# A change to a kernel

A Trainium2 kernel in Tile. Each change is traced through the code before it is run; then its result is given, and at the end why.

## The inputs

From the reference program:

~~~python
D_MODEL = 1024
BATCH = 1
SEQ = 512
DEPTH = 1
D_MIX = D_MODEL
HEAD_DIM = 64
SB_HEADS = 8
SB_WIDTH = SB_HEADS * HEAD_DIM
SG_HEADS = 8
SG_WIDTH = SG_HEADS * HEAD_DIM
D_IN = 3 * SB_WIDTH + 2 * SG_WIDTH
CHUNK = 128
Q_BLOCK = 128
N_GROUPS = 4
EXPERTS_PER_GROUP = 8
TOP_K = 2
D_EXPERT = 512
EPS = 1e-6
kernel_name = "hymba_style_stickbreak_sgmlp_hiermoe"
_drawn_inputs = setup_inputs
def setup_inputs(seed: int = 0) -> dict:
    key = jax.random.key(seed)
    ks = jax.random.split(key, 20)
    f32 = jnp.float32
    nrm = lambda k, shape, s: jax.random.normal(k, shape, f32) * s
    gain = lambda k, shape: 1.0 + 0.02 * jax.random.normal(k, shape, f32)
    L, G, E = DEPTH, N_GROUPS, EXPERTS_PER_GROUP
    return {
        "x": jax.random.normal(ks[0], (BATCH, SEQ, D_MODEL), f32),
        "attn_norm_g": gain(ks[1], (L, D_MODEL)),
        "w_in": nrm(ks[2], (L, D_MODEL, D_IN), D_MODEL ** -0.5),
        "sg_norm_g": gain(ks[3], (L, SG_WIDTH)),
        "w_spatial": nrm(ks[4], (L, SG_HEADS, CHUNK, CHUNK), CHUNK ** -0.5),
        "b_spatial": gain(ks[5], (L, SG_HEADS, CHUNK)),
        "sb_out_norm_g": gain(ks[6], (L, SB_WIDTH)),
        "sg_out_norm_g": gain(ks[7], (L, SG_WIDTH)),
        "w_out": nrm(ks[8], (L, D_MIX, D_MODEL), D_MIX ** -0.5),
        "ffn_norm_g": gain(ks[9], (L, D_MODEL)),
        "w_router_group": nrm(ks[10], (L, D_MODEL, G), D_MODEL ** -0.5),
        "b_router_group": nrm(ks[11], (L, G), 0.01),
        "w_router_expert": nrm(ks[12], (L, G, D_MODEL, E), D_MODEL ** -0.5),
        "b_router_expert": nrm(ks[13], (L, G, E), 0.01),
        "w_gate": nrm(ks[14], (L, G, E, D_MODEL, D_EXPERT), D_MODEL ** -0.5),
        "w_up": nrm(ks[15], (L, G, E, D_MODEL, D_EXPERT), D_MODEL ** -0.5),
        "w_down": nrm(ks[16], (L, G, E, D_EXPERT, D_MODEL), D_EXPERT ** -0.5),
        "final_norm_g": gain(ks[17], (D_MODEL,)),
    }
def setup_inputs(seed=0):
    import zlib
    import numpy as np
    out = dict(_drawn_inputs(seed))
    spreads = {}
    factors = {'sg_norm_g': 5.018,
     'b_spatial': 3.899,
     'sb_out_norm_g': 3.166,
     'sg_out_norm_g': 4.167,
     'ffn_norm_g': 3.012,
     'b_router_group': 4.4,
     'b_router_expert': 4.963,
     'final_norm_g': 2.876}
    for name, (base, spread) in spreads.items():
        noise = np.random.default_rng([zlib.crc32(name.encode()), seed]).standard_normal(out[name].shape)
        drawn = base * np.exp(spread * noise) if base else spread * noise
        out[name] = __import__('jax').numpy.asarray(drawn.astype(out[name].dtype))
    for name, factor in factors.items():
        out[name] = (out[name] * factor).astype(out[name].dtype)
    return out
~~~

## The kernel

This version passes the check below. Parts that the changes do not touch are left out, as marked.

~~~python
from contextlib import ExitStack
import concourse.bass as bass
import concourse.tile as tile
from concourse import mybir
from concourse.masks import make_identity
from concourse._compat import with_exitstack
F32 = mybir.dt.float32
F32R = mybir.dt.float32r
BF = mybir.dt.bfloat16
I32 = mybir.dt.int32
AF = mybir.ActivationFunctionType
OP = mybir.AluOpType
AX = mybir.AxisListType
ET = mybir.EngineType
PS = bass.MemoryType.PSUM
DR = bass.MemoryType.DRAM
P = 128
T = 512
NCH = 4
D = 1024
KD = 8
NH = 8
E = 32
F = 512
EPS = 1e-6
BIG = 1.0e30
SLOTS = 96
SL0 = 48
SL2 = 64
SL1 = SLOTS - SL0
R0 = SLOTS - SL2
PAD = 4096.0
NRB = 2
BUSY = (4, 2, 2, 6)
WARM = 10
LAG = 0
LEAD = 6
LEADT = 10
RPOOL = (1, 3)
PROG = ("qA aA qB f6 aB f2 tA hA lA tB sA f4 uA f2 x IA jA HB lB f1 mA eA f3 sB uB f3 x IB jB mB eB f5 x V f1",
        "qA aA qB aB f4 tA hA lA tB sA x f6 uA f4 IA jA HB lB mA eA f2 sB uB f2 IB jB mB eB f1 x V f2",
        "qA aA qB aB f4 tA hA lA tB sA x f6 uA f4 IA jA HB lB mA eA f2 sB uB f2 IB jB mB eB f1 x V f2",
        "w8 qA aA qB aB f4 tA hA lA tB sA x f6 uA f4 IA jA HB lB mA eA f2 sB uB f2 IB jB mB eB G f2 x V")
F1 = 7
NP = 2
E0 = 0
GUU = (0, 1)
NRC = 0
NSB = 8
NYB = 3
CB = 1
EV = (0, 1)
SPL = (0, 0, 1, 1, 2, 3, 4, 5, 5, 6, 7, 8, 9, 9, 9, 9, 9, 9)
POOLP = ((0, 2), (0, 2), (0,))
@with_exitstack
def layer_kernel(ctx, tc, xr, xT, gT, w_inT, w_inR, sgg, wsT, bsp, sbg, sog, w_out, ffp, ffg, wr, br,
                 w_gate, w_up, w_down, fing, out, dbg=None):
    nc = tc.nc
    dma = nc.sync.dma_start
    def bcast(ap2d, cols):
        return bass.AP(tensor=ap2d.tensor, offset=ap2d.offset, ap=[[0, P], [1, cols]])
    per = ctx.enter_context(tc.tile_pool(name="per", bufs=1))
    split = ctx.enter_context(tc.tile_pool(name="split", bufs=NSB))
    splits = [split] * NSB
    ringa = ctx.enter_context(tc.tile_pool(name="ringa", bufs=2))
    dram = ctx.enter_context(tc.tile_pool(name="dram", bufs=1, space=DR))
    h = per.tile([P, NCH, D], F32, name="h")
    xn_d = dram.tile([T, D], F32, name="xn_d")
    def raw_tile(name, pool=None):
        return (pool or ringa).tile([P, 4096], F32, tag="raw", name=name)
    def next_split():
        splits.append(splits.pop(0))
        return splits[-1]
    def more_splits(n, name, at):
        pool = ctx.enter_context(tc.tile_pool(name=name, bufs=n, side="right"))
        splits[at:at] = [pool] * n
    def split_piece(src, name, pool=False, at=None, later=None):
        if at is None:
            hi, lo = (next_split().tile(list(src.shape), F32R, tag="hi", name=f"{i}_{name}") for i in ("hi", "lo"))
        else:
            hi, lo = (at[0].tile(list(src.shape), F32R, tag=t_, bufs=at[1], name=f"{t_}_{name}")
                      for t_ in ("yh", "yl"))
        nc.scalar.copy(hi, src)
        def low(*i):
            (nc.gpsimd if pool else nc.vector).tensor_tensor(lo[:, *i], src[:, *i], hi[:, *i].bitcast(F32),
                                                             op=OP.subtract)
        if later is None:
            low()
        else:
            later.append(low)
        return hi, lo
    def mm3(ps, l, r, first, last):
        (lh, ll), (rh, rl) = l, r
        nc.tensor.matmul(ps, lh, rh, start=first, stop=False)
        nc.tensor.matmul(ps, lh, rl, start=False, stop=False)
        nc.tensor.matmul(ps, ll, rh, start=False, stop=last)
    fea_s, feb_s, xtp = ExitStack(), ExitStack(), ExitStack()
    fea = fea_s.enter_context(tc.tile_pool(name="fea", bufs=1))
    fec = fea_s.enter_context(tc.tile_pool(name="fec", bufs=1))
    feb = feb_s.enter_context(tc.tile_pool(name="feb", bufs=1))
    xt = xtp.enter_context(tc.tile_pool(name="xtp", bufs=1, side="right")).tile([P, KD, T], F32, name="xt")
    gTs = per.tile([P, KD], F32, name="gTs")
    wqk = [raw_tile("wqk0").rearrange("p (b k c) -> p b k c", b=4, k=KD), None, None]
    wrow = [None, None]
    def load_wT(t_, i):
        dma(wqk[t_][:, i], w_inT[:, t_ * 4 + i])
    begin = ExitStack()
    begin.enter_context(tc.manual_schedule())
    def load_wR(i):
        wrow[i] = raw_tile(f"wr{i}").rearrange("p (k c) -> p k c", k=KD)
        for k in range(0, KD, 2):
            dma(wrow[i][:, k:k + 2], w_inR[:, i, k:k + 2])
    dma(gTs, gT)
    for k in range(KD):
        if k % 2 == 0:
            for i in range(2):
                dma(wqk[0][:, i, k:k + 2], w_inT[:, i, k:k + 2])
        dma(xt[:, k], xT[:, k])
    load_wR(0)
    for c in range(NCH):
        dma(h[:, c], xr[c * P:(c + 1) * P])
    load_wT(0, 2)
    load_wT(0, 3)
    nc.scalar.preload_act_table_set("natural_log_exp_and_others")
    identf = per.tile([P, P], F32, name="identf")
    make_identity(nc, identf)
    jp = feb.tile([P, P], I32, name="jp")
    nc.gpsimd.iota(jp, pattern=[[1, P]], base=0, channel_multiplier=-1)
    mhalf = per.tile([P, NCH], F32, name="mhalf")
    nc.gpsimd.memset(mhalf, -0.5)
    slotf = per.tile([P, P], F32, name="slotf")
    nc.gpsimd.iota(slotf, pattern=[[1, P]], base=0, channel_multiplier=0, allow_small_or_imprecise_dtypes=True)
    second = per.tile([P, 1], F32, name="second")
    sec = feb.tile([P, P], F32, name="sec")
    nc.gpsimd.iota(sec, pattern=[[1, SL2], [0, 2]], base=R0, channel_multiplier=0,
                   allow_small_or_imprecise_dtypes=True)
    tlocf = per.tile([P, 1], F32, name="tlocf")
    nc.gpsimd.iota(tlocf, pattern=[[0, 1]], base=0, channel_multiplier=1, allow_small_or_imprecise_dtypes=True)
    codes = per.tile([P, NCH], F32, name="codes")
    nc.gpsimd.iota(codes, pattern=[[1, NCH]], base=-32, channel_multiplier=0, allow_small_or_imprecise_dtypes=True)
    tokc = per.tile([P, NCH], F32, name="tokc")
    nc.gpsimd.iota(tokc, pattern=[[P, NCH]], base=-int(PAD), channel_multiplier=1, allow_small_or_imprecise_dtypes=True)
    desc = per.tile([P, 32], F32, name="desc")
    nc.gpsimd.iota(desc, pattern=[[-1, 32]], base=32, channel_multiplier=0, allow_small_or_imprecise_dtypes=True)
    def rsqrt(dst, ms, n, add=EPS):
        nc.vector.tensor_scalar(ms, ms, add, None, op0=OP.add)
        nc.gpsimd.tensor_tensor(dst, ms, mhalf[:, :n], op=OP.pow)
    attp, zps = ExitStack(), ExitStack()
    mp = attp.enter_context(tc.tile_pool(name="mp", bufs=2, space=PS))
    zp = zps.enter_context(tc.tile_pool(name="zp", bufs=2, space=PS))
    def busy(pool, tag, n):
        ps = pool.tile([P, 512], F32, tag=tag, name="idle")
        for _ in range(n):
            nc.tensor.matmul(ps[:, :P], identf, identf, start=True, stop=True)
    xhi = fea.tile([P, KD, T], F32R, tag="mh", name="xhi")
    xlo = fea.tile([P, KD, T], F32R, tag="ml", name="xlo")
    def split_T(t_, i, pool=False):
        return split_piece(wqk[t_][:, i], f"w{t_}_{i}", pool)
    def split_pairs(i):
        hi, lo = (next_split().tile([P, KD, P], F32R, tag="hi", name=f"{n}_w0_{i}") for n in ("hi", "lo"))
        def pair(k):
            ks, src = slice(k, k + 2), wqk[0][:, i, k:k + 2]
            nc.scalar.copy(hi[:, ks], src)
            nc.vector.tensor_tensor(lo[:, ks], src, hi[:, ks].bitcast(F32), op=OP.subtract)
        return (hi, lo), pair
    (wq0, wq0_pair), (wk0, wk0_pair) = split_pairs(0), split_pairs(1)
    busy(mp, "mm", WARM)
    zq = zp.tile([P, 3, T], F32, tag="z", name="zq")
    for k in range(KD + LAG):
        if k < KD and k % 2 == 0:
            wq0_pair(k)
            wk0_pair(k)
        if k < KD:
            nc.scalar.activation(xhi[:, k], xt[:, k], AF.Copy, scale=gTs[:, k:k + 1])
            nc.vector.scalar_tensor_tensor(xlo[:, k], xt[:, k], gTs[:, k:k + 1], xhi[:, k].bitcast(F32),
                                           op0=OP.mult, op1=OP.subtract)
            mm3(zq[:, 0], (wq0[0][:, k], wq0[1][:, k]), (xhi[:, k], xlo[:, k]), k == 0, k == KD - 1)
        if k >= LAG:
            kk = k - LAG
            mm3(zq[:, 1], (wk0[0][:, kk], wk0[1][:, kk]), (xhi[:, kk], xlo[:, kk]), kk == 0, kk == KD - 1)
    nc.vector.scalar_tensor_tensor(sec, sec, 1.0, identf, op0=OP.mult, op1=OP.mult, accum_out=second)
    nc.vector.tensor_tensor(second, second, tlocf, op=OP.subtract)
    identb = feb.tile([P, P], BF, name="identb")
    nc.vector.tensor_copy(identb, identf)
    ucum = feb.tile([P, P], F32R, name="ucum")
    nc.vector.tensor_scalar(ucum, jp, 0.0, -1.0, op0=OP.is_le, op1=OP.mult)
    mones = feb.tile([P, P], F32R, name="mones")
    nc.vector.tensor_scalar(mones, jp, 0.0, -1.0, op0=OP.mult, op1=OP.add)
    cmask = feb.tile([P, P], BF, name="cmask")
    nc.vector.tensor_scalar(cmask, jp, 0.0, -BIG, op0=OP.is_le, op1=OP.mult)
    sggs = per.tile([P, NCH], F32, name="sggs")
    sbgs = per.tile([P, NCH], F32, name="sbgs")
    sogs = per.tile([P, NCH], F32, name="sogs")
    for t_, s_ in ((sggs, sgg), (sbgs, sbg), (sogs, sog)):
        dma(t_, s_)
    ms1 = per.tile([P, NCH], F32, name="ms1")
    rs1 = per.tile([P, NCH], F32, name="rs1")
    vgn = feb.tile([P, NCH, 512], F32, name="vgn")
    uT = feb.tile([P, NCH, T], F32, name="uT")
    sbT = feb.tile([P, NCH, T], F32, name="sbT")
    rsB = feb.tile([P, T], F32, name="rsB")
    xtp.close()
    att = ExitStack()
    ap_ = att.enter_context(tc.tile_pool(name="ap", bufs=1, side="right"))
    vr = ap_.tile([P, NCH, 512], F32, name="vr")
    steps, needs, at_step = [], [], [0]
    def add_T(t_, i, evac, lead, pool=False):
        cell, base = {}, len(steps)
        needs.append((base - lead, lambda: cell.update(w=split_T(t_, i, pool))))
        def step(k):
            if k == 0:
                cell["ps"] = mp.tile([P, T], F32, tag="mm", name=f"pT{t_}_{i}")
            w, wl = cell["w"]
            mm3(cell["ps"], (w[:, k], wl[:, k]), (xhi[:, k], xlo[:, k]), k == 0, k == KD - 1)
            if k == KD - 1:
                evac(cell["ps"])
        steps.extend((step, k) for k in range(KD))
    def add_R(i, evac, order, lead, pool):
        cell, base, seen = {}, len(steps), set()
        def split_R(j):
            cell[j] = split_piece(wrow[i][:, 2 * j:2 * j + 2], f"w{i}_{j}", j in pool)
        def step(c, k):
            if k == 0:
                cell["ps", c] = mp.tile([P, 512], F32, tag="mm", name=f"pR{i}_{c}")
            ps, ts_ = cell["ps", c], slice(c * P, (c + 1) * P)
            hi, lo = cell[k // 2]
            mm3(ps, (xhi[:, k, ts_], xlo[:, k, ts_]), (hi[:, k % 2], lo[:, k % 2]), k == 0, k == KD - 1)
            if k == KD - 1:
                evac(c, ps)
        for n, (c, k) in enumerate(order):
            if k // 2 not in seen:
                seen.add(k // 2)
                needs.append((base + n - lead, lambda j=k // 2: split_R(j)))
            steps.append((step, c, k))
    def ahead_of(n):
        while needs and needs[0][0] <= at_step[0] + n:
            needs.pop(0)[1]()
    def fill(n):
        for _ in range(n):
            ahead_of(0)
            f_, *a = steps[at_step[0]]
            at_step[0] += 1
            f_(*a)
    OFF = {0: 0, 1: 512, 3: 896, 2: 1024}
    ZW = 1280
    st, QK = {}, {}
    def evac_qk(hp, nm, ps, scale):
        t = ap_.tile([P, T], F32, tag="qk", bufs=2, name=f"{nm}{hp}")
        nc.vector.scalar_tensor_tensor(t, ps, scale, rsB, op0=OP.mult, op1=OP.mult)
        evacs.append(lambda: parts_qk(hp, nm, t))
    def parts_qk(hp, nm, t):
        st_ = ap_.tile([P, 2, T], F32R, tag=nm + "s", name=f"{nm}s{hp}")
        lo = ap_.tile([P, T], F32R, tag=nm + "l", name=f"{nm}l{hp}") if nm == "q" else None
        halves = slice(0, 64), slice(64, P)
        for r in range(2):
            own, other = halves[r], halves[1 - r]
            nc.scalar.copy(st_[own, r], t[own])
            if nm == "q":
                nc.scalar.copy(st_[other, r], t[own])
            nc.vector.tensor_tensor(st_[other, r] if lo is None else lo[own], t[own], st_[own, r].bitcast(F32),
                                    op=OP.subtract)
        QK[hp, nm] = (st_, lo)
    evacs = []
    def late_evacs():
        while evacs:
            evacs.pop(0)()
    def row_scales():
        for c in range(NCH):
            if c % 2 == 0:
                nc.scalar.activation(vgn[:, 2:4].rearrange("p a b -> p (a b)"), h[:, c], AF.Square,
                                     scale=1.0 / 32.0, accum_out=ms1[:, c:c + 1])
            else:
                nc.vector.scalar_tensor_tensor(vgn[:, 0:2].rearrange("p a b -> p (a b)"), h[:, c], 1.0 / 1024.0,
                                               h[:, c], op0=OP.mult, op1=OP.mult, accum_out=ms1[:, c:c + 1])
        rsqrt(rs1, ms1, NCH)
    def row_scales_T():
        for c in range(NCH):
            nc.tensor.transpose(zq[:, 2, c * P:(c + 1) * P], rs1[:, c:c + 1].to_broadcast([P, P]), identf)
        nc.scalar.copy(rsB, zq[:, 2])
    def att_qk(hd):
        hp, r0 = hd // 2, (hd % 2) * 64
        z = zp.tile([P, 1536], F32, tag="z", name=f"z{hd}")
        (qs, ql), (ks_, _) = QK[hp, "q"], QK[hp, "k"]
        rs_ = slice(r0, r0 + 64)
        for c in range(NCH):
            zc = z[:, OFF[c]:OFF[c] + T - c * P]
            ks = slice(c * P, (c + 1) * P)
            nc.tensor.matmul(zc, ks_[:, hd % 2, ks], qs[:, hd % 2, c * P:], start=c != 3, stop=False,
                             skip_group_check=True)
            nc.tensor.matmul(zc, ks_[rs_, hd % 2, ks], ql[rs_, c * P:], start=False, stop=False,
                             skip_group_check=True)
            nc.tensor.matmul(z[:, OFF[c]:OFF[c] + P], identb, cmask, start=False, stop=True, skip_group_check=True)
        st[hd] = {"z": z, "t": ap_.tile([P, ZW], F32, tag="t", bufs=2, name=f"t{hd}")}
    def att_act(hd):
        z, t = st[hd]["z"][:, :ZW], st[hd]["t"]
        nc.scalar.activation(t, z, AF.Abs)
        nc.scalar.activation(t, t, AF.Exp, scale=-1.0)
        nc.scalar.activation(t, t, AF.Ln, bias=1.0)
    def att_s(hd):
        z, t = st[hd]["z"][:, :ZW], st[hd]["t"]
        nc.vector.scalar_tensor_tensor(t, z, 0.0, t, op0=OP.max, op1=OP.add)
    def att_hi(hd, nm, copy):
        src = st[hd]["t"][:, 0 if nm == "s" else 512:]
        hi = st[hd][nm + "h"] = ap_.tile(list(src.shape), F32R, tag=nm + "h", name=f"{nm}h{hd}")
        copy(hi, src)
    def att_lo(hd, nm):
        src, hi = st[hd]["t"][:, 0 if nm == "s" else 512:], st[hd][nm + "h"]
        lo = st[hd][nm + "l"] = ap_.tile(list(src.shape), F32R, tag=nm + "l", name=f"{nm}l{hd}")
        nc.vector.tensor_tensor(lo, src, hi.bitcast(F32), op=OP.subtract)
    def att_sum(hd):
        t = st[hd]["t"]
        for a, b, n in ((OFF[2] + P, OFF[3], P), (OFF[1] + P, OFF[2], 2 * P)):
            nc.vector.tensor_tensor(t[:, a:a + n], t[:, a:a + n], t[:, b:b + n], op=OP.add)
    def att_cum(hd, lhs, nm, shift):
        z = st[hd]["z"]
        for x in (st[hd][nm + "h"], st[hd][nm + "l"]):
            for c in range(NCH - shift):
                w = T - (c + shift) * P
                src, dst = OFF[c + shift] - shift * 512, OFF[c] + shift * P
                nc.tensor.matmul(z[:, dst:dst + w], lhs, x[:, src:src + w], start=False, stop=False,
                                 skip_group_check=True)
    def att_exp(hd):
        nc.scalar.activation(st[hd]["t"], st[hd]["z"][:, :ZW], AF.Exp)
    def att_av(hp):
        for c in range(NCH):
            o, w = OFF[c], T - c * P
            for r in range(2):
                hd = 2 * hp + r
                nc.tensor.matmul(st[hd]["z"][r * 64:r * 64 + 64, c * P:512], vr[:, c, hd * 64:(hd + 1) * 64],
                                 st[hd]["t"][:, o:o + w], start=c == 0, stop=c == NCH - 1, skip_group_check=True)
        for r in range(2):
            nc.vector.tensor_copy(sbT[r * 64:r * 64 + 64, hp], st[2 * hp + r]["z"][r * 64:r * 64 + 64, :512])
    sqs, rsb = {}, {}
    def branch_sq(b, src, hp):
        if hp == 0:
            sqs[b] = feb.tile([P, T], F32, name=f"sq{b}")
            nc.scalar.activation(sqs[b], src[:, hp], AF.Square)
        else:
            t = feb.tile([P, T], F32, tag="sqt", bufs=2, name=f"sqt{b}_{hp}")
            nc.scalar.activation(t, src[:, hp], AF.Square)
            nc.gpsimd.tensor_tensor(sqs[b], sqs[b], t, op=OP.add)
    def branch_split(b, src, g, hp):
        nc.scalar.activation(mh[:, b * 4 + hp], src[:, hp], AF.Copy, scale=g[:, hp:hp + 1])
        nc.vector.scalar_tensor_tensor(ml[:, b * 4 + hp], src[:, hp], g[:, hp:hp + 1],
                                       mh[:, b * 4 + hp].bitcast(F32), op0=OP.mult, op1=OP.subtract)
    def branch_scale(b):
        pm = mp.tile([P, T], F32, tag="mm", name=f"pm{b}")
        for c in range(NCH):
            nc.tensor.matmul(pm[:, c:c + 1], sqs[b][:, c * P:(c + 1) * P], meanc, start=True, stop=True,
                             skip_group_check=True)
        msb = per.tile([P, NCH], F32, name=f"msb{b}")
        nc.vector.tensor_copy(msb, pm[:, :NCH])
        rsb[b] = per.tile([P, NCH], F32, name=f"rb{b}")
        rsqrt(rsb[b], msb, NCH)
    meanc = per.tile([P, 1], F32, name="meanc")
    nc.vector.memset(meanc, 1.0 / 512.0)
    wst = feb.tile([P, NH, P], F32, name="wst")
    bB = feb.tile([P, NCH, P], F32, name="bB")
    msv = per.tile([P, NCH], F32, name="msv")
    rsv = per.tile([P, NCH], F32, name="rsv")
    held = []
    def ev_vg(c, ps):
        if held is None:
            gelu_vg(c, ps)
        else:
            held.append(lambda: gelu_vg(c, ps))
    def gelu_vg(c, ps):
        nc.scalar.activation(vgn[:, c], ps, AF.Gelu_apprx_tanh, scale=rs1[:, c:c + 1])
        sq_ = feb.tile([P, T], F32, tag="sqt", bufs=2, name=f"sqv{c}")
        nc.scalar.activation(sq_, vgn[:, c], AF.Square, scale=512.0 ** -0.5, accum_out=msv[:, c:c + 1])
        rsqrt(rsv[:, c:c + 1], msv[:, c:c + 1], 1)
        nc.vector.tensor_scalar(vgn[:, c], vgn[:, c], rsv[:, c:c + 1], None, op0=OP.mult)
    def ev_u(hp, ps):
        nc.vector.tensor_tensor(uT[:, hp], ps, rsB, op=OP.mult)
        f_ = lambda: nc.scalar.activation(uT[:, hp], uT[:, hp], AF.Gelu_apprx_tanh)
        if held is None:
            f_()
        else:
            held.append(f_)
    def load_qk(t_):
        wqk[t_] = raw_tile(f"wqk{t_}").rearrange("p (b k c) -> p b k c", b=4, k=KD)
        for i in range(4):
            load_wT(t_, i)
    wo, PW = [None, None], {}
    def load_wo(b):
        wo[b] = raw_tile(f"wo{b}").rearrange("p (k c) -> p k c", k=NCH)
        for n in range(2):
            dma(wo[b][:, :, n * 512:(n + 1) * 512], w_out[b][:, :, n * 512:(n + 1) * 512])
    def split_wo(b, n, i):
        src = wo[b][:, 2 * i:2 * i + 2, n * 512:(n + 1) * 512]
        PW.setdefault((b, n), []).append(split_piece(src, f"o{b}_{n}_{i}"))
    def also(f_, *a):
        needs.append((needs[-1][0], lambda: f_(*a)))
    add_R(0, lambda c, ps: nc.scalar.activation(vr[:, c], ps, AF.Copy, scale=rs1[:, c:c + 1]),
          [(c, k) for j in range(4) for c in (0, 1) for k in (2 * j, 2 * j + 1)]
          + [(c, k) for c in (2, 3) for k in range(KD)], LEAD, RPOOL)
    also(load_wR, 1)
    for hp in range(1, NCH):
        for j, (nm, scale) in enumerate((("q", 0.125), ("k", 1.0))):
            add_T(hp // 2, 2 * (hp % 2) + j, lambda ps, hp=hp, nm=nm, scale=scale: evac_qk(hp, nm, ps, scale),
                  LEAD if (hp, j) == (1, 0) else LEADT, True)
        if hp % 2:
            also(load_qk, hp // 2 + 1)
    for hp in (0, 1):
        add_T(2, hp, lambda ps, hp=hp: ev_u(hp, ps), LEADT, True)
    add_R(1, ev_vg, [(c, k) for c in range(NCH) for k in range(KD)], LEAD, RPOOL)
    also(load_wo, 0)
    for hp in (2, 3):
        add_T(2, hp, lambda ps, hp=hp: ev_u(hp, ps), LEAD if hp == 2 else LEADT, True)
    also(load_wo, 1)
    fill(12)
    row_scales()
    fill(2)
    row_scales_T()
    evac_qk(0, "q", zq[:, 0], 0.125)
    evac_qk(0, "k", zq[:, 1], 1.0)
    fill(2)
    late_evacs()
    fill(F1)
    def both(hp):
        att_av(hp)
        branch_sq(0, sbT, hp)
    ops = {"q": att_qk, "a": att_act, "t": att_s, "s": att_sum, "e": att_exp,
           "h": lambda hd: att_hi(hd, "s", nc.vector.tensor_copy), "H": lambda hd: att_hi(hd, "s", nc.scalar.copy),
           "i": lambda hd: att_hi(hd, "n", nc.vector.tensor_copy), "I": lambda hd: att_hi(hd, "n", nc.scalar.copy),
           "l": lambda hd: att_lo(hd, "s"), "j": lambda hd: att_lo(hd, "n"),
           "u": lambda hd: att_cum(hd, ucum, "s", 0), "m": lambda hd: att_cum(hd, mones, "n", 1)}
    for hp in range(NCH):
        for x in PROG[hp].split():
            if x[0] == "f":
                fill(int(x[1:]))
            elif x == "x":
                late_evacs()
            elif x == "V":
                both(hp)
            elif x[0] == "w":
                ahead_of(int(x[1:]))
            elif x == "G":
                nc.scalar.preload_act_table_set("gelu_apprx_tanh_and_others")
                held, now = None, held
                for f_ in now:
                    f_()
            else:
                ops[x[0]](2 * hp + (x[1] == "B"))
    att.close()
    ringb = ctx.enter_context(tc.tile_pool(name="ringb", bufs=NRB, side="right"))
    more_splits(4, "split2", len(splits))
    keep = ctx.enter_context(tc.tile_pool(name="keep", bufs=1, side="right"))
    tril = feb.tile([P, P], F32, name="tril")
    nc.gpsimd.tensor_scalar(tril, jp, 0.0, None, op0=OP.is_ge)
    dma(wst, wsT)
    nc.gpsimd.tensor_tensor(wst, wst, tril[:, None, :].to_broadcast([P, NH, P]), op=OP.mult)
    for r in range(2):
        dma(bB[r * 64:(r + 1) * 64], bass.AP(tensor=bsp.tensor, offset=bsp.offset + r * P,
                                             ap=[[0, 64], [2 * P, NCH], [1, P]]))
    W = {}
    nraw = [0]
    def load_w(e, i):
        t_ = raw_tile(f"r{e}_{i}", rings[nraw[0] % len(rings)])
        nraw[0] += 1
        n = 4 if (e, i) == (E - 1, 2) else NP if e >= E0 else 1
        for j in range(n):
            js = slice(j * 4096 // n, (j + 1) * 4096 // n)
            dma(t_[:, js], (w_gate, w_up, w_down)[i][e][:, js])
        W.setdefault(e, [None] * 3)[i] = t_
    order = [(0, 0), (0, 1)] + [x for e in range(1, E - 1) for x in ((e, 0), (e - 1, 2), (e, 1))]
    order += [(E - 1, 0), (E - 1, 1), (E - 2, 2), (E - 1, 2)]
    nload = [0]
    def load_next(n=1):
        for x in order[nload[0]:nload[0] + n]:
            load_w(*x)
        nload[0] += n
    rings = [ringb] * NRB + [ringa] * 2
    load_next(NRB)
    wrs = fec.tile([P, KD, 36], F32, name="wrs")
    dma(wrs, wr)
    ffgs = fec.tile([P, KD], F32, name="ffgs")
    dma(ffgs, ffg)
    brB = fec.tile([P, 36], F32, name="brB")
    dma(brB, bcast(br, 36))
    fill(len(steps) - at_step[0] - 10)
    for n, i in ((0, 0), (0, 1), (1, 0)):
        split_wo(0, n, i)
    fill(10)
    nc.scalar.preload_act_table_set("natural_log_exp_and_others")
    mh = fea.tile([P, KD, T], F32R, tag="mh", name="mhi")
    ml = fea.tile([P, KD, T], F32R, tag="ml", name="mlo")
    zps.close()
    wp = ExitStack()
    op_ = wp.enter_context(tc.tile_pool(name="op", bufs=3, space=PS))
    tp = wp.enter_context(tc.tile_pool(name="tp", bufs=1, space=PS))
    rp = wp.enter_context(tc.tile_pool(name="rp", bufs=1, space=PS))
    def wo_mm(ps, b, n, c, *ks):
        ts_ = slice(c * P, (c + 1) * P)
        for k in ks:
            hi, lo = PW[b, n][k // 2]
            mm3(ps, (mh[:, b * 4 + k, ts_], ml[:, b * 4 + k, ts_]), (hi[:, k % 2], lo[:, k % 2]), k == 0, k == 3)
    def wo_add(ps, b, n, c):
        cs = slice(n * 512, (n + 1) * 512)
        nc.vector.scalar_tensor_tensor(h[:, c, cs], ps, rsb[b][:, c:c + 1], h[:, c, cs], op0=OP.mult, op1=OP.add)
    def mix(hp):
        mx = mp.tile([P, T], F32, tag="mm", name=f"mx{hp}")
        for c in range(NCH):
            for r in range(2):
                hd = 2 * hp + r
                nc.tensor.matmul(mx[r * 64:(r + 1) * 64, c * P:(c + 1) * P], vgn[:, c, hd * 64:(hd + 1) * 64],
                                 wst[:, hd], start=True, stop=True, skip_group_check=True)
        tmp = feb.tile([P, T], F32, tag="sqt", bufs=2, name=f"tm{hp}")
        nc.vector.scalar_tensor_tensor(tmp.rearrange("p (c t) -> p c t", c=NCH), mx.rearrange("p (c t) -> p c t", c=NCH),
                                       sggs[:, hp:hp + 1], bB[:, hp, None, :].to_broadcast([P, NCH, P]),
                                       op0=OP.mult, op1=OP.add)
        nc.vector.tensor_tensor(uT[:, hp], uT[:, hp], tmp, op=OP.mult)
    XS, PC, GU, HS, YS, SG, SEL = {}, {}, {}, {}, {}, {}, {}
    def split_w(e, i, *pcs, pool=None, at=None, later=None):
        for pc in pcs:
            src = W[e][i][:, pc * 1024:(pc + 1) * 1024].rearrange("p (a c) -> p a c", a=2)
            PC[e, i, pc] = split_piece(src, f"e{e}_{i}_{pc}", pc in (POOLP[i] if pool is None else pool), at, later)
    early_splits = [(split_wo, 0, 1, 1), (split_wo, 1, 0, 0), (split_wo, 1, 0, 1), (split_wo, 1, 1, 0),
                    (split_wo, 1, 1, 1)]
    early_splits += [(split_w, 0, 0, pc) for pc in range(4)]
    def ahead(u):
        for f_ in early_splits[SPL[u]:SPL[u + 1]]:
            f_[0](*f_[1:])
            if f_ in ((split_wo, 0, 1, 1), (split_w, 0, 0, 0), (split_w, 0, 0, 3)):
                load_next()
# ... lines 526 to 534 left out
    for u in range(8):
        n, c = divmod(u, 4)
        ps = op_.tile([P, 512], F32, tag="o", name=f"o0_{n}_{c}")
# ... lines 538 to 550 left out
    early = ctx.enter_context(tc.tile_pool(name="early", bufs=1, side="right"))
    xg = [early.tile([SLOTS, D], F32, name="xg0")]
    nc.gpsimd.memset(xg[0], 0.0)
    rws = ExitStack()
    rw = rws.enter_context(tc.tile_pool(name="rw", bufs=1))
    ffB = rw.tile([P, KD, P], F32, name="ffB")
    dma(ffB, bcast(ffp, D))
    trib = rw.tile([P, P], BF, name="trib")
    nc.gpsimd.tensor_scalar(trib, slotf, tlocf, None, op0=OP.is_gt)
    onesb = rw.tile([P, P], BF, name="onesb")
    nc.gpsimd.memset(onesb, 1.0)
    def labels(t_, *runs):
        o = 0
        for v, w, m in runs:
            nc.gpsimd.iota(t_[:, o:o + w * m], pattern=[[1, w], [0, m]], base=v, channel_multiplier=0,
                           allow_small_or_imprecise_dtypes=True)
            o += w * m
    lab1 = rw.tile([P, SL1], F32, name="lab1")
    labels(lab1, (SL2, R0, 1), (SL0, SL2 - SL0, 1))
    perm = early.tile([P, 2, P], F32, name="perm")
# ... lines 571 to 574 left out
    lg = rp.tile([P, NCH, 36], F32, name="lg")
    pos_ps = rp.tile([P, 160], F32, name="pos_ps")
    sps = mp.tile([P, 64], F32, tag="mm", name="sps")
    msh = rw.tile([P, 2, NCH], F32, name="msh")
    rs2 = per.tile([P, NCH], F32, name="rs2")
    L = rw.tile([P, NCH, 36], F32, name="L")
    G4 = L[:, :, :4]
    gm = rw.tile([P, NCH], F32, name="gm")
    m1 = rw.tile([P, NCH], F32, name="m1")
    m2 = rw.tile([P, NCH], F32, name="m2")
    oab = keep.tile([P, 2, NCH, 32], BF, name="oab")
    code = rw.tile([P, 2, NCH, 2, 32], BF, name="code")
    soh = rw.tile([P, 2, NCH, SL0], BF, name="soh")
    pos = keep.tile([P, 2, NCH], F32, name="pos")
    hT, xn = {}, {}
    def rt(name, *shape, dt=F32):
        return rw.tile([P, *shape], dt, name=name)
    def tred(o, i, op):
        nc.vector.tensor_reduce(o, i, axis=AX.X, op=op)
    def square(c, n):
        sq_ = rw.tile([P, 512], BF, tag="sq", bufs=1, name=f"rsq{c}_{n}")
        nc.scalar.activation(sq_, h[:, c, n * 512:(n + 1) * 512], AF.Square,
                             scale=1.0 / 32.0, accum_out=msh[:, n, c:c + 1])
        if n == 0:
            nc.vector.tensor_scalar(msh[:, 0, c:c + 1], msh[:, 0, c:c + 1], EPS, None, op0=OP.add)
        else:
            rsqrt(rs2[:, c:c + 1], msh[:, 1, c:c + 1], 1, msh[:, 0, c:c + 1])
    def with_gain(c, n, eng):
        if n == 0:
            xn[c] = rw.tile([P, KD, P], F32, tag="xn", bufs=2, name=f"xn{c}")
        ps_ = slice(n * 64, (n + 1) * 64)
        eng.tensor_tensor(xn[c][:, :, ps_], h[:, c, n * 512:(n + 1) * 512].rearrange("t (p k) -> t k p", k=KD),
                          ffB[:, :, ps_], op=OP.mult)
    def store_xn(c):
        nc.scalar.activation(xn[c], xn[c], AF.Copy, scale=rs2[:, c:c + 1])
        dma(xn_d[c * P:(c + 1) * P], xn[c])
    def turn(c, n):
        pt = tp.tile([P, 512], F32, tag="pt", name=f"pt{c}_{n}")
        for k in range(4):
            kk = n * 4 + k
            nc.tensor.transpose(pt[:, k * P:(k + 1) * P], h[:, c, kk * P:(kk + 1) * P], identf)
        hT[c, n] = rw.tile([P, 4, P], F32, tag="hT", bufs=2, name=f"hT{c}_{n}")
        nc.scalar.copy(hT[c, n], pt.rearrange("p (k t) -> p k t", k=4))
    def logits(c, n):
        for k in range(4):
            nc.tensor.matmul(lg[:, c], hT[c, n][:, k], wrs[:, n * 4 + k], start=n == 0 and k == 0,
                             stop=n == 1 and k == 3, skip_group_check=True)
    def first_max(name, val, mx, n):
        sc = rw.tile([P, n], F32, tag=f"sc{n}", bufs=2, name=name + "_s")
        m = rw.tile([P, 1], F32, tag="fm", bufs=4, name=name + "_m")
        nc.vector.scalar_tensor_tensor(sc, val, mx, desc[:, :n], op0=OP.is_equal, op1=OP.mult)
        yield
        tred(m, sc, OP.max)
        yield
        return sc, m
    def route(c):
# ... lines 631 to 636 left out
        pen = rw.tile([P, 4], F32, tag="pen", bufs=2, name=f"pen{c}")
        nc.vector.tensor_scalar(pen, sc, m, -BIG, op0=OP.not_equal, op1=OP.mult)
        yield
        em = rw.tile([P, 32], F32, tag="em", bufs=2, name=f"em{c}")
# ... lines 641 to 659 left out
    def go(n, *gens):
        for _ in range(n):
            for g in gens:
                next(g, None)
    def pos_mm(c):
        ms = [(trib if cc == c else onesb, oab[:, w, cc]) for cc in range(c + 1) for w in range(2)]
        for i, (l_, r_) in enumerate(ms):
            nc.tensor.matmul(pos_ps[:, c * 32:(c + 1) * 32], l_, r_, start=i == 0, stop=i == len(ms) - 1,
                             skip_group_check=True)
    def positions(c):
        for w in range(2):
            jk = rw.tile([P, 32], F32, tag="jk", bufs=2, name=f"jk{c}_{w}")
            nc.vector.scalar_tensor_tensor(jk, pos_ps[:, c * 32:(c + 1) * 32], 1.0, oab[:, w, c], op0=OP.mult,
                                           op1=OP.mult, accum_out=pos[:, w, c:c + 1])
        nc.vector.tensor_tensor(soh[:, :, c], slotf[:, None, :SL0].to_broadcast([P, 2, SL0]),
                                pos[:, :, c:c + 1].to_broadcast([P, 2, SL0]), op=OP.is_equal)
    def onehot(oh, lab, n, sh):
        nc.vector.tensor_tensor(oh[:, :, :n], lab[:, None, :n].to_broadcast([P, 8, n]),
                                sh.rearrange("p w c -> p (w c)")[:, :, None].to_broadcast([P, 8, n]), op=OP.is_equal)
    def shifted(base, pool, name):
        sh = pool.tile([P, 2, NCH], F32, tag="ssh", bufs=1, name=f"ssh{name}")
        nc.vector.tensor_scalar(sh, pos, float(-base), None, op0=OP.add)
        return sh
    def rows_mm(ps, oh, cs, n):
        for c in cs:
            for w in range(2):
                nc.tensor.matmul(ps[:n], oh[:, w, c], code[:, w, c].rearrange("p a e -> p (a e)"),
                                 start=w == 0 and c == 0, stop=w == 1 and c == NCH - 1, skip_group_check=True)
    def rows(ps, name, n):
        tl = rw.tile([P, 32], F32, tag="stl", bufs=1, name=f"stl{name}")
        nc.vector.tensor_scalar(tl[:n], ps[:n, :32], PAD, None, op0=OP.add)
        gi = keep.tile([P, 32], I32, name=f"gi{name}")
        nc.vector.scalar_tensor_tensor(gi[:n], ps[:n, 32:], 128.0, tl[:n], op0=OP.mult, op1=OP.add)
        return gi
    R = [route(c) for c in range(NCH)]
    for u in range(9):
        c, n = divmod(u, 2)
        pc, pn = divmod(u - 1, 2)
        if u < 8:
            ps = op_.tile([P, 512], F32, tag="o", name=f"o1_{n}_{c}")
# ... lines 700 to 737 left out
    ge = keep.tile([P, NCH, 4], F32, name="ge")
    rr = keep.tile([P, NCH], F32, name="rr")
# ... lines 740 to 748 left out
    for c in range(NCH):
        for w in range(2):
            nc.tensor.matmul(pos_ps[:, 128:160], onesb, oab[:, w, c], start=c == 0 and w == 0,
                             stop=c == NCH - 1 and w == 1, skip_group_check=True)
    GI = [rows(sps, "a", SL0)]
    def gather(e, part):
        n, o = ((SL0, SL1), (SL1, 0))[part]
        gi = GI[part]
        nc.gpsimd.indirect_dma_start(out=xg[e % 2][o:o + n], out_offset=None, in_=xn_d,
                                     in_offset=bass.IndirectOffsetOnAxis(ap=gi[:n, e:e + 1], axis=0),
                                     bounds_check=T - 1, oob_is_err=False)
    counts = {}
    def count(e, en):
        if (e, en) not in counts:
            counts[e, en] = nc.values_load(cnt[:1, e:e + 1], engines=[en], min_val=0, max_val=T)
        return counts[e, en]
    def over(e):
        with tc.If(count(e, ET.Pool) > SL0):
            gather(e, 1)
    gather(0, 0)
    cnt = keep.tile([P, 33], I32, name="cnt")
    nc.vector.tensor_copy(cnt[:, :32], pos_ps[:, 128:160])
    gb = tp.tile([P, 64], F32, tag="pt", name="spsb")
# ... lines 772 to 775 left out
    busy(op_, "o", BUSY[3])
    GI.append(rows(gb, "b", SL1))
    over(0)
    cmx = rt("cmx", 1)
    tred(cmx, pos_ps[:, 128:160], OP.max)
    two = keep.tile([P, 32], F32, name="two")
    nc.vector.tensor_scalar(two, pos_ps[:, 128:160], float(SL2), None, op0=OP.is_le)
    nc.vector.tensor_copy(cnt[:, 32:33], cmx)
    rsel = keep.tile([P, 32], F32, name="rsel")
# ... lines 785 to 789 left out
    late = ctx.enter_context(tc.tile_pool(name="late", bufs=1))
    xg.append(late.tile([SLOTS, D], F32, name="xg1"))
# ... lines 792 to 795 left out
    mo = ctx.enter_context(tc.tile_pool(name="mo", bufs=1))
    def tokens(name):
        t_ = mo.tile([P, T], mybir.dt.int16, tag="tokf", name="tokf" + name)
        nc.gpsimd.iota(t_, pattern=[[1, T]], base=0, channel_multiplier=0)
        return t_
    def weights(name):
        gs, den = (mo.tile([P, NCH], F32, tag=t_, name=t_ + name) for t_ in ("gs", "den"))
        cw = mo.tile([P, 2, NCH], F32, tag="cw", name="cw" + name)
        cf = mo.tile([P, 8, 2, 32], F32, tag="oh", bufs=2, name="cf" + name)
# ... lines 805 to 813 left out
    def slot_tables(ps, oh, cf):
        for i in range(8):
            nc.tensor.matmul(ps, oh[i], cf[:, i].rearrange("p a e -> p (a e)"), start=i == 0, stop=i == 7)
    psg = ctx.enter_context(tc.tile_pool(name="psg", bufs=2, space=PS))
    psm = ctx.enter_context(tc.tile_pool(name="psm", bufs=6, space=PS))
    def bank(name, *shape):
        return psm.tile([P, *shape], F32, tag="m", name=name)
    S2 = 2 * SLOTS
    def blocks(t_, k):
        return t_[:, :k * S2].rearrange("p (k s a) -> p k s a", k=k, a=2)
    def parts(xs, x):
        nc.scalar.copy(xs[:, :, :, 0], x)
        nc.vector.tensor_tensor(xs[:, :, :, 1], x, xs[:, :, :, 0].bitcast(F32), op=OP.subtract)
    xs2 = [mo.tile([P, KD * S2 + 2 * R0], F32R, name=f"xs_{i}") for i in range(2)]
    hs1 = mo.tile([P, 4 * S2 + 2 * R0], F32R, name="hs")
    for t_ in (*xs2, hs1):
        nc.scalar.activation(t_[:, -2 * R0:], identf[:, :2 * R0], AF.Copy, scale=0.0)
    def prep(e):
        xs = xs2[e % 2]
        for n in range(2):
            px = bank(f"px{e}_{n}", 4, SLOTS)
            for k in range(4):
                kk = 4 * n + k
                nc.tensor.transpose(px[:, k], xg[e % 2][:, kk * P:(kk + 1) * P], identf[:SLOTS, :SLOTS])
            ks = slice(4 * n, 4 * n + 4)
            parts(blocks(xs, KD)[:, ks], px)
        XS[e] = xs
        SEL[e] = mo.tile([P, SLOTS], F32, tag="sel", bufs=2, name=f"sel{e}")
        nc.vector.tensor_scalar(SEL[e], slotf[:, :SLOTS], rsel[:, e:e + 1], None, op0=OP.is_equal)
    def product(e, terms, first, last):
        mm = nc.tensor.matmul
# ... lines 845 to 855 left out
    def gate_up(e, i):
        ps = GU[e, i] = psg.tile([P, F], F32, tag="gu", name=f"gu{e}_{i}")
        product(e, [(XS[e], k, PC[e, i, k // 2][0][:, k % 2], PC[e, i, k // 2][1][:, k % 2], ps)
                    for k in range(KD)], [k == 0 for k in range(KD)], [k == KD - 1 for k in range(KD)])
    def evac(e, i, eng=None, pool=None):
        SG[e, i] = (pool or mo).tile([P, 4, P], F32, tag="hi" if pool else "sg", name=f"sg{e}_{i}")
        (nc.scalar.copy, nc.vector.tensor_copy)[EV[i] if eng is None else eng](
            SG[e, i], GU[e, i].rearrange("s (p j) -> s j p", j=4))
    def turned(e, i):
        ft = bank(f"ft{e}_{i}", 4, SLOTS)
        for j in range(4):
            nc.tensor.matmul(ft[:, j], SG[e, i][:, j], SEL[e], start=True, stop=True, skip_group_check=True)
        return ft
    def act_gate(e):
        g = mo.tile([P, 4, SLOTS], F32, tag="g", name=f"g{e}")
        nc.scalar.activation(g, turned(e, 0), AF.Silu)
        SG[e] = g
    def gated(e):
        nc.vector.tensor_tensor(SG[e], turned(e, 1), SG[e], op=OP.mult)
    def act_up(e, hs=None):
        gated(e)
        HS[e] = hs1 if hs is None else hs
        parts(blocks(HS[e], 4), SG[e])
    def down(e):
        YS[e] = [bank(f"y{e}_{n}", 512) for n in range(2)]
        b = [(j, n) for j in range(4) for n in range(2)]
        product(e, [(HS[e], j, PC[e, 2, j][0][:, n], PC[e, 2, j][1][:, n], YS[e][n]) for j, n in b],
                [j == 0 for j, _ in b], [j == 3 for j, _ in b])
    def results(e, ph=None, pl=None, tag=None):
        if tag is None:
            yh = mo.tile([P, D], F32R, tag="yh", bufs=NYB, name=f"yh{e}")
            yl = mo.tile([P, D], F32R, tag="yl", bufs=NYB, name=f"yl{e}")
        else:
            yh, yl = ph.tile([P, D], F32R, tag=tag, name=f"yh{e}"), pl.tile([P, D], F32R, tag=tag, name=f"yl{e}")
        for n in range(2):
            cs = slice(n * 512, (n + 1) * 512)
            nc.scalar.activation(yh[:, cs], YS[e][n], AF.Copy, scale=tab[:, 1, e:e + 1])
            nc.vector.scalar_tensor_tensor(yl[:, cs], YS[e][n], tab[:, 1, e:e + 1], yh[:, cs].bitcast(F32),
                                           op0=OP.mult, op1=OP.subtract)
        YS[e] = (yh, yl)
    OHT = {}
    def target(e, at=None):
        OHT[e] = mo.tile([P, T], F32R, tag="oh", bufs=2, name=f"oh{e}") if at is None else at
        (nc.vector if at is None else nc.gpsimd).tensor_scalar(OHT[e], tokf, tab[:, 0, e:e + 1], None, op0=OP.is_equal)
    def add_rows(ps, e, u, first, last):
        (yh, yl), oh = YS[e], OHT[e]
        c, n = divmod(u, 2)
        for i, y in enumerate((yh, yl)):
            nc.tensor.matmul(ps, oh[:, c * P:(c + 1) * P], y[:, n * 512:(n + 1) * 512], start=first and i == 0,
                             stop=last and i == 1)
    def into_h(ps, u):
        c, n = divmod(u, 2)
        cs = slice(n * 512, (n + 1) * 512)
        nc.vector.tensor_tensor(h[:, c, cs], ps, h[:, c, cs], op=OP.add)
    def combine(es, *units):
        for u in units:
            ps = bank(f"cb{es[0]}_{u}", 512)
            for e in es:
                add_rows(ps, e, u, e == es[0], e == es[-1])
            into_h(ps, u)
    tab = keep.tile([P, 2, 32], F32, name="tab")
    def tables():
        tabd = mo.tile([P, 2, 32], F32, name="tabd")
        cf = weights("t")
        ohf = mo.tile([P, 8, SLOTS], F32, tag="yh", bufs=NYB, name="ohf")
# ... lines 921 to 936 left out
    EN = [ET.PE, ET.Activation, ET.DVE, ET.Pool, ET.SP]
    def big(e, nm, gi, tf, tok):
        def tl(name, *shape):
            return mo.tile([P, *shape], F32, tag="yh", bufs=NYB, name=name + nm)
        def weights_of(i):
            for j in range(4):
                w = mo.tile([P, 1024], F32, tag="yl", bufs=NYB, name=f"w2{nm}_{i}_{j}")
                dma(w, (w_gate, w_up, w_down)[i][e][:, j * 1024:(j + 1) * 1024])
                yield j, w
# ... lines 946 to 951 left out
        for n in range(2):
            px = bank(f"p2{nm}_{n}", 4, P)
            for k in range(4):
                kk = 4 * n + k
# ... lines 956 to 958 left out
        for i in range(2):
            ps = bank(f"g2{nm}_{i}", F)
            for j, w in weights_of(i):
                for a in range(2):
                    nc.tensor.matmul(ps, x2[:, 2 * j + a], w[:, a * 512:(a + 1) * 512], start=j == 0 and a == 0,
                                     stop=j == 3 and a == 1)
            pg.append(ps)
        g2 = tl("gg", 4, P)
        nc.scalar.activation(g2, pg[0].rearrange("s (p j) -> s j p", j=4), AF.Silu)
        nc.vector.tensor_tensor(g2, pg[1].rearrange("s (p j) -> s j p", j=4), g2, op=OP.mult)
        ft = bank(f"f2{nm}", 4, P)
        for j in range(4):
            nc.tensor.transpose(ft[:, j], g2[:, j], identf)
        h2 = tl("h2", 4, P)
        nc.vector.tensor_copy(h2, ft)
        y2 = tl("y2", D)
        py = [bank(f"yy{nm}_{n}", 512) for n in range(2)]
        for j, w in weights_of(2):
            for n in range(2):
# ... lines 978 to 982 left out
        for c in range(NCH):
            for n in range(2):
                cs = slice(n * 512, (n + 1) * 512)
                ps = bank(f"c2{nm}_{c}_{n}", 512)
                nc.tensor.matmul(ps, oh[:, c * P:(c + 1) * P], y2[:, cs], start=True, stop=True)
                nc.vector.tensor_tensor(h[:, c, cs], ps, h[:, c, cs], op=OP.add)
    def beyond():
        n_max = nc.values_load(cnt[:1, 32:33], engines=EN, min_val=0, max_val=T)
        with tc.If(n_max > SLOTS):
            tok, cf = tokens("b"), weights("b")
            for j in range(4):
                with tc.If(n_max > SLOTS + j * P):
                    oh2 = mo.tile([P, 8, P], F32, tag="yh", bufs=NYB, name=f"oh2{j}")
# ... lines 996 to 998 left out
                    tf = mo.tile([P, 2, 32], F32, tag="tf", name=f"tf{j}")
                    gi = mo.tile([P, 32], I32, tag="gi2", name=f"gi2{j}")
# ... lines 1001 to 1090 left out
    def adds(u, *es_):
        new = u not in last
        if new:
            last[u] = psg.tile([P, F], F32, tag="gu", name=f"cl{u}") if u in GUU else bank(f"cl{u}", 512)
        for e in es_:
            add_rows(last[u], e, u, new and e == es_[0], e == b)
    split_w(b, 0, 2, 3, pool=(2,))
    load_next()
# ... lines 1099 to 1120 left out
    finB = next_split().tile([P, D], F32, tag="hi", name="finB")
# ... lines 1122 to 1131 left out
    ms3 = per.tile([P, NCH, 2], F32, name="ms3")
    rs3 = per.tile([P, NCH], F32, name="rs3")
    sq3 = next_split().tile([P, 512], F32, tag="hi", name="sq3")
    o = [next_split().tile([P, D], F32, tag="hi", name=f"o{c}") for c in range(NCH)]
    def squares(c, n):
        cs = slice(n * 512, (n + 1) * 512)
        nc.scalar.activation(sq3, h[:, c, cs], AF.Square, scale=1.0 / 32.0, accum_out=ms3[:, c, n:n + 1])
    def mean(c):
        nc.vector.tensor_scalar(ms3[:, c, :1], ms3[:, c, :1], ms3[:, c, 1:], EPS, op0=OP.add, op1=OP.add)
        nc.gpsimd.tensor_tensor(rs3[:, c:c + 1], ms3[:, c, :1], mhalf[:, :1], op=OP.pow)
    def gained(c, *ns):
        cs = slice(ns[0] * 512, ns[-1] * 512 + 512)
        nc.gpsimd.tensor_tensor(o[c][:, cs], h[:, c, cs], finB[:, cs], op=OP.mult)
        return c, cs
    def scaled(c, cs, act=False):
        if act:
            nc.scalar.activation(o[c][:, cs], o[c][:, cs], AF.Copy, scale=rs3[:, c:c + 1])
        else:
            nc.vector.scalar_tensor_tensor(o[c][:, cs], h[:, c, cs], rs3[:, c:c + 1], finB[:, cs], op0=OP.mult,
                                           op1=OP.mult)
        dma(out[c * P:(c + 1) * P, cs], o[c][:, cs])
    halves = slice(0, 512), slice(512, D)
    def unit(u):
        c, n = divmod(u, 2)
        adds(u, *((a, b) if c > 0 else (b,)))
        into_h(last[u], u)
        squares(c, n)
# ... lines 1159 to 1187 left out
    def cols(v, n):
        return c(v.reshape(n, P).T)
# ... lines 1190 to 1213 left out
_OUT = (1, 512, 1024)
def kernel(**inputs):
# ... lines 1216 to 1220 left out
    aps = {k: nc.dram_tensor(k, a.shape, mybir.dt.from_np(a.dtype), kind="ExternalInput").ap()
           for k, a in arrays.items()}
    res = nc.dram_tensor("res", (T, D), F32, kind="ExternalOutput").ap()
# ... lines 1224 to 1228 left out
~~~

## The check

Each version is built for the chip and then run in the instruction-level simulator with its race detector on. The run must end, and the outputs must be finite and agree with the reference within bounds. A version can fail by a data race, a semaphore race, a deadlock, NaN or inf, wrong values, a read of memory that it has not written, or a refusal by the build. The simulator fills memory that was never written with NaN and refuses most reads of bytes that still belong to an earlier tile. Tile gives a tile its slot at its first write; tiles of one tag take their slots in the order in which the code first writes them, while other ready work may be reordered; a deadlock over slots is found when the kernel is built.

## Change 1, to the kernel above

~~~diff
--- before.py
+++ after.py
@@ -37,10 +37,10 @@
 LEAD = 6
 LEADT = 10
 RPOOL = (1, 3)
-PROG = ("qA aA qB f6 aB f2 tA hA lA tB sA f4 uA f2 x IA jA HB lB f1 mA eA f3 sB uB f3 x IB jB mB eB f5 x V f1",
-        "qA aA qB aB f4 tA hA lA tB sA x f6 uA f4 IA jA HB lB mA eA f2 sB uB f2 IB jB mB eB f1 x V f2",
-        "qA aA qB aB f4 tA hA lA tB sA x f6 uA f4 IA jA HB lB mA eA f2 sB uB f2 IB jB mB eB f1 x V f2",
-        "w8 qA aA qB aB f4 tA hA lA tB sA x f6 uA f4 IA jA HB lB mA eA f2 sB uB f2 IB jB mB eB G f2 x V")
+PROG = ("qA aA qB f6 aB f2 tA hA lA tB sA f4 uA f3 IA jA HB lB f1 mA eA x f3 sB uB f3 IB jB x f1 mB eB f5 x V f2",
+        "qA aA qB aB f4 tA hA lA tB sA x f6 uA f4 IA jA HB lB mA eA f2 sB uB f2 IB jB f1 mB x eB f1 V f2",
+        "qA aA qB aB f4 tA hA lA tB sA x f6 uA f4 IA jA HB lB mA eA f2 sB uB f2 IB jB f1 mB x eB f1 V f2",
+        "w8 qA aA qB aB f4 tA hA lA tB sA x f6 uA f4 IA jA HB lB mA eA f2 sB uB f2 IB jB f1 mB eB G f1 x V")
 F1 = 7
 NP = 2
 E0 = 0
@@ -247,7 +247,7 @@
     def evac_qk(hp, nm, ps, scale):
         t = ap_.tile([P, T], F32, tag="qk", bufs=2, name=f"{nm}{hp}")
         nc.vector.scalar_tensor_tensor(t, ps, scale, rsB, op0=OP.mult, op1=OP.mult)
-        evacs.append(lambda: parts_qk(hp, nm, t))
+        evacs.append((hp, lambda: parts_qk(hp, nm, t)))
     def parts_qk(hp, nm, t):
         st_ = ap_.tile([P, 2, T], F32R, tag=nm + "s", name=f"{nm}s{hp}")
         lo = ap_.tile([P, T], F32R, tag=nm + "l", name=f"{nm}l{hp}") if nm == "q" else None
@@ -261,9 +261,9 @@
                                     op=OP.subtract)
         QK[hp, nm] = (st_, lo)
     evacs = []
-    def late_evacs():
-        while evacs:
-            evacs.pop(0)()
+    def late_evacs(hp):
+        while evacs and evacs[0][0] <= hp:
+            evacs.pop(0)[1]()
     def row_scales():
         for c in range(NCH):
             if c % 2 == 0:
@@ -415,7 +415,7 @@
     evac_qk(0, "q", zq[:, 0], 0.125)
     evac_qk(0, "k", zq[:, 1], 1.0)
     fill(2)
-    late_evacs()
+    late_evacs(0)
     fill(F1)
     def both(hp):
         att_av(hp)
@@ -430,7 +430,7 @@
             if x[0] == "f":
                 fill(int(x[1:]))
             elif x == "x":
-                late_evacs()
+                late_evacs(hp + 1)
             elif x == "V":
                 both(hp)
             elif x[0] == "w":
~~~

### Trace

1. The diff, hunk by hunk.
- `PROG`: the four strings get new fill counts, and the first three new places for `x`. Touched: the order of projection steps (PSUM tag "mm", pool `mp`, `bufs=2`), attention steps (tag "z"), and SBUF tags "qk", "qs", "ql", "ks".
- `evac_qk`: queues the pair `(hp, lambda)` in `evacs` instead of a bare lambda.
- `late_evacs(hp)`: pops only while the head entry's `hp` is at most the argument.
- The call before the loop becomes `late_evacs(0)`.
- In the loop, `x` calls `late_evacs(hp + 1)`.

2. Step table, needed by every later count. `add_R(0)` gives 4·(2·2)+2·8 = 32 steps, 0–31. Six `add_T` calls of 8 follow: q1 32–39, k1 40–47, q2 48–55, k2 56–63, q3 64–71, k3 72–79. Then u0 is 80–87 and u1 88–95. `add_R(1, ev_vg, ...)` runs `for c in range(NCH) for k in range(KD)`: c0 96–103, c1 104–111, c2 112–119, c3 120–127. u2 and u3 take 128–143, for a total of 144. Before the loop, fills 12+2+2+7 give 23 executed steps.

3. New names and types. `evacs[0][0] <= hp` compares integers, and `evacs.pop(0)[1]()` calls the lambda. `evac_qk(0, ...)` queues q0 and k0 with hp 0, so `late_evacs(0)` drains both. The loop variable `hp` is in scope at the `x` branch. No caller keeps the old signature in the printed code. This closes.

4. First trip, hp 0, starting at 23. f6 gives 29, f2 31, f4 35, f3 38, f1 39, f3 42, f3 45. q1's evacuation (step 39) falls in the f3 that reaches 42. Then `IB jB x` calls `late_evacs(1)`, which drains q1. f1 gives 46 and f5 gives 51, so k1's evacuation (step 47) is queued. The next `x` drains k1, then V, then f2 gives 53.
Is a `qs` or `ks` slot overwritten too early? These tags have one buffer, and heads 0 and 1 read them in `qA` and `qB`, which are written before either `x`. QK[1] holds both halves before trip 1 begins. `att_av(0)` needs `vr[:, 3]`, evacuated at step 31, well behind. Sound.

5. Trip 1, hp 1, starting at 53. f4 gives 57: q2 (step 55) is queued, and `x` with argument 2 drains it after `qA` and `qB`. f6 gives 63, f4 67: k2 (step 63) is queued. f2 69, f2 71, f1 72: step 71 runs and queues q3.
Does q3 go out before its turn, or overrun tag "qk" with `bufs=2`? The tiles in order are q2, k2, q3; q3 takes q2's slot, whose reader `parts_qk` was already issued. The second `x` pops k2 (hp 2) and stops at q3 (hp 3 > 2). f1 73, V, f2 75. The new hp filter does its work here, and QK[2] is complete.

6. Trip 2, hp 2, starting at 75, with q3 pending. `qA qB` read QK[2]. f4 79, `x` with argument 3 drains q3. f6 85 passes step 79, so k3 is queued and uses k2's freed slot. f4 89, f2 91, f2 93, f1 94, then `x` drains k3. f1 95, V, f2 97. QK[3] is complete before trip 3. The q/k side therefore holds everywhere.

7. Trip 3, hp 3, starting at 97. f4 gives 101, f6 107, f4 111, then after `eA` f2 113, after `sB uB` f2 115, after `IB jB` f1 116. Then come `mB eB G`, f1 117, `x` (empty) and V.
Which vg steps run before `G`? Steps 96 to 115, so c0 and c1 complete and c2 starts: step 112 is the second step of the f2 after `eA`.

8. What happens to the PSUM tiles of c0 and c1? `ev_vg` does `held.append(lambda: gelu_vg(c, ps))` while `held is not None`, and only the `G` branch sets `held` to None and runs the lambdas. So each vg tile keeps its "mm" slot unread until `G`. `ev_u` differs: it reads `ps` into `uT` at once and holds only the Gelu on SBUF.
The slots are `mp ... bufs=2`. u1 takes one slot and is evacuated at step 95. c0 takes the other, c1 takes u1's, and c2 at step 112 needs c0's. Its `cell["ps", c] = mp.tile(..., tag="mm")` is first written by the matmul of step 112.

9. Could the slot come free some other way? c0's only reader is the `nc.scalar.activation(vgn[:, c], ps, AF.Gelu_apprx_tanh, ...)` in `gelu_vg`, written after `G`. The region runs under `begin.enter_context(tc.manual_schedule())`, and no close of `begin` is printed before this point, so program order should be kept. Step 112's matmul waits for that ScalarE read.
ScalarE must first run what stands ahead of it, including `IB` (head 7's "nh" copy) and `eB` (the exp of head 7's z). `eB` reads z after the matmuls of `uB` and `mB`, which stand after step 112 on TensorE. The Trainium skill's TensorE page says MATMULs start and complete in program order, and the PSUM page says ScalarE's queue is strict FIFO. So TensorE waits for ScalarE's Gelu, and that Gelu stands behind an exp that waits for TensorE: a cycle.

10. Check against the earlier constants. Old fills per trip are 27, 21, 21: 23 → 50 → 71 → 92. Before `G` come 4+6+4+2+2 = 18, giving 110: steps up to 109, so c2 is untouched at `G`. The final f2 reaches 112 after the held Gelus are written. The old program therefore never asks for a third "mm" slot while two are held; the new one is ahead by 6 steps at `G`, and 4 of those (112–115) belong to c2.

11. Remaining places. Could spare PSUM absorb a third tile? `mp` takes 2 banks and `zp` 2×3 banks, all 8, and the tag is fixed at two slots anyway. After the loop, `fill(len(steps) - at_step[0] - 10)` is 144−117−10 = 17, positive and self-adjusting. The split ring is asked for in the same `needs` order; its lead moves with the steps, and its readers are those same steps.

12. Weighing. The reworked q/k evacuation is correct on every trip. The added fills push vg chunk 2 ahead of `G` while chunks 0 and 1 hold both "mm" slots, and release depends on instructions behind the blocked matmul. This needs no unlucky timing: it follows from the written order, and slot deadlocks are found at build. The only doubt is whether the builder might move the Gelu of c0 earlier, which manual scheduling speaks against. The forecast is a deadlock over the "mm" slots, reported when the kernel is built.

Verdict before the run: it deadlocks (chance of passing: 4 in 100).

### Result

The version deadlocked.

~~~text
DeadlockException: Deadlock detected!
Tile pR1_2_1151 (needed by I-1152, InstMatmult from kernel.py::94) is waiting for a slot of tag 'mm' of pool 'mp' (bufs=2); all of that tag's slots are held by pR1_0_1036, pR1_1_1103.
If the tiles on a line above must be live at the same time, raise bufs= for their tag or give some of them another tag.
  line 1224, in kernel: with tile.TileContext(nc) as tc:
~~~

## Trying a fix

Steps 8 and 9 of the trace found this: `pR1_2_1151` is vg chunk 2, begun at step 112 before `G`, while `pR1_0_1036` and `pR1_1_1103` hold both `mm` slots for held Gelus. Only 15 fills fit before `G` from 97; 19 stand there, so four move behind `V`.

~~~diff
--- before.py
+++ after.py
@@ -41,5 +41,5 @@
         "qA aA qB aB f4 tA hA lA tB sA x f6 uA f4 IA jA HB lB mA eA f2 sB uB f2 IB jB f1 mB x eB f1 V f2",
         "qA aA qB aB f4 tA hA lA tB sA x f6 uA f4 IA jA HB lB mA eA f2 sB uB f2 IB jB f1 mB x eB f1 V f2",
-        "w8 qA aA qB aB f4 tA hA lA tB sA x f6 uA f4 IA jA HB lB mA eA f2 sB uB f2 IB jB f1 mB eB G f1 x V")
+        "w8 qA aA qB aB f4 tA hA lA tB sA x f4 uA f2 IA jA HB lB mA eA f2 sB uB f2 IB jB f1 mB eB G f1 x V f4")
 F1 = 7
 NP = 2
~~~

Fills before `G` are 4+4+2+2+2+1 = 15, so 97 becomes 112 and step 111 is the last; chunks 0 and 1 take two `mm` slots, and chunk 2 starts after their Gelus are written. The loop still ends at 117, and the later `fill` stays 17. The q/k drains are untouched. The limit is met with no spare step. What remains is a fault in the reordered drains that the build stopped before reaching, which the recount does not show. Chance of passing: 92 in 100.

The patched version passed the check.

The run confirms that stopping at step 111 before `G` clears the slot deadlock and that no further checked fault shows; the patched version was not run on a chip. The patch cures the fault for the check. It gives up four projection steps among the attention steps before `G`, and leaves no spare step. Trimming the added fills of earlier trips is another place to mend, untested here.

## Why change 1 failed

The rule, given by the code, with the waiter and the slot holders borne out by the message, is that a third "mm" tile may not be first written while both slots hold tiles whose readers wait, through their data or their engine's written order, for that write or for work behind it. `ev_vg` puts those reads off until `G`. Before the change the strings reached only 110 there, with chunk 2 still unopened, and that protected these lines.

On a chip. The build stops while the instructions are being ordered, so no program exists and nothing reaches a chip.

The trace in hindsight. Step 8 decided the case and holds: the held lambdas keep both "mm" slots until `G`. Step 7 supplied the arithmetic and holds on a recount.

Step 9 rested partly on manual scheduling, since no close of `begin` is printed before that place. The result settles the doubt kept in step 12 that the builder might move chunk 0's Gelu earlier: it did not. The message names the slot holders and the waiter; the TensorE and ScalarE chain of step 9 is not named in it. The patched version passed with the `x` calls where the change put them, which agrees with steps 4 to 6 on the q/k evacuations.

To carry over. When fill counts move in a schedule whose PSUM evacuations are deferred to a later marker, recount the steps reached before that marker and check that the unread tiles of the tag do not exceed its `bufs`.
